# A change to a kernel

A Trainium2 kernel in Tile. Each change is traced through the code before it is run; then its result is given, and at the end why.

## The inputs

From the reference program:

~~~python
D_MODEL = 1024
BATCH = 1
SEQ = 256
DEPTH = 2
GRID_W = 64
CTX_LEN = 256
HEAD_DIM = 64
Q_BLOCK = 128
ROPE_THETA = 10000.0
EPS = 1e-6
N_EVEN = (DEPTH + 1) // 2
N_ODD = DEPTH // 2
A_WIDTH = D_MODEL // 2
A_GROUPS = A_WIDTH // HEAD_DIM
CHUNK = 128
B_HEADS = D_MODEL // (4 * HEAD_DIM)
B_WIDTH = B_HEADS * 2 * HEAD_DIM
E_SPLITS = (A_WIDTH, 2 * A_WIDTH, 2 * A_WIDTH + B_WIDTH, 2 * A_WIDTH + 2 * B_WIDTH)
E_IN = 2 * A_WIDTH + 3 * B_WIDTH
C_HEADS = (D_MODEL // 2) // HEAD_DIM
C_KV_HEADS = 2
C_GROUP = C_HEADS // C_KV_HEADS
C_WIDTH = C_HEADS * HEAD_DIM
C_KV_WIDTH = C_KV_HEADS * HEAD_DIM
D_WIDTH = D_MODEL // 2
D_BLOCKS = D_WIDTH // HEAD_DIM
CONV_W = 4
LRU_C = 8.0
O_SPLITS = (C_WIDTH, C_WIDTH + C_KV_WIDTH, C_WIDTH + 2 * C_KV_WIDTH, C_WIDTH + 2 * C_KV_WIDTH + D_WIDTH)
O_IN = C_WIDTH + 2 * C_KV_WIDTH + 2 * D_WIDTH
FFN_DIM = 2816
N_EXPERTS = 8
TOP_K = 2
kernel_name = 'hybrid_diffusion_gmlp_diffattn_gqa_rglru_moe'
~~~

The reference program's inputs, by name, type and shape:

~~~text
x: float32 [1, 256, 1024]
c: float32 [1, 1024]
ctx: float32 [1, 256, 1024]
c_ctx: float32 [1024]
w_mod: float32 [2, 1024, 6144]
b_mod: float32 [2, 6144]
norm_mix_g: float32 [2, 1024]
norm_ffn_g: float32 [2, 1024]
w_out: float32 [2, 1024, 1024]
e_w_in: float32 [1, 1024, 2560]
a_norm_g: float32 [1, 512]
a_ws: float32 [1, 8, 128, 128]
a_bs: float32 [1, 8, 128]
b_qnorm_g: float32 [1, 64]
b_knorm_g: float32 [1, 64]
b_lq1: float32 [1, 64]
b_lk1: float32 [1, 64]
b_lq2: float32 [1, 64]
b_lk2: float32 [1, 64]
b_subln_g: float32 [1, 128]
ffn_w1: float32 [1, 1024, 2816]
ffn_w3: float32 [1, 1024, 2816]
ffn_w2: float32 [1, 2816, 1024]
o_w_in: float32 [1, 1024, 1792]
c_qnorm_g: float32 [1, 64]
c_knorm_g: float32 [1, 64]
d_conv_w: float32 [1, 4, 512]
d_conv_b: float32 [1, 512]
d_wa: float32 [1, 2, 8, 64, 64]
d_ba: float32 [1, 2, 512]
d_wx: float32 [1, 2, 8, 64, 64]
d_bx: float32 [1, 2, 512]
d_lambda: float32 [1, 2, 512]
router_w: float32 [1, 1024, 8]
router_b: float32 [1, 8]
moe_w1: float32 [1, 8, 1024, 2816]
moe_w3: float32 [1, 8, 1024, 2816]
moe_w2: float32 [1, 8, 2816, 1024]
~~~

## The kernel

This version passes the check below. Parts that the changes do not touch are left out, as marked.

~~~python
import math
from collections import deque
from contextlib import ExitStack, nullcontext
import numpy as np
import concourse.bacc as bacc
import concourse.bass as bass
import concourse.tile as tile
from concourse import mybir
from concourse.bass_utils import run_bass_kernel_spmd
F32 = mybir.dt.float32
F32R = mybir.dt.float32r
I32 = mybir.dt.int32
# ... lines 13 to 17 left out
D = 1024
T = 256
FF = 2816
# ... lines 21 to 24 left out
C_ID, C_TRI, C_IOTA, C_IOTA2, C_COS, C_SIN, C_Z, C_Z1, C_LOW, C_E, C_CAP = 0, 128, 256, 384, 512, 640, 768, 832, 896, 960, 968
C_N = 976
GROUPS = (1, 5, 3, 3, 3, 2, 2, 2)
CAPS = tuple(32 * g for g in GROUPS)
BUNDLES = (
    (((0, 0),) * 4,),
    (tuple((1, g) for g in range(4)), ((1, 4), (2, 0), (2, 1), (2, 2))),
    (((5, 0), (5, 1), (6, 0), (6, 1)),),
# ... lines 33 to 41 stand in the diff
    c[:, C_ID:C_ID + 128] = np.eye(128)
    c[:, C_TRI:C_TRI + 128] = np.triu(np.ones((128, 128)), 1)
    c[:, C_IOTA:C_IOTA + 128] = np.arange(128)
    c[:, C_IOTA2:C_IOTA2 + 128] = np.arange(128) % 32
    half = 16
    freqs = np.float32(10000.0) ** (-np.arange(half, dtype=np.float32) / np.float32(half))
    t = np.arange(T)
    cos = np.zeros((T, 64), np.float32)
    sin = np.zeros((T, 64), np.float32)
# ... lines 51 to 69 left out
def layout(inputs):
    a = {n: np.ascontiguousarray(np.asarray(v)) for n, v in inputs.items()}
    wr = a["router_w"][0].reshape(8, 128, NE).transpose(1, 0, 2).reshape(128, 64)
    vec = np.concatenate([a[n].reshape(-1, 128).T for n, _ in SMALL] + [wr], axis=1)
# ... lines 74 to 77 left out
    gone = [n for n, _ in SMALL if n != "norm_ffn_g"] + ["router_w"]
    return {**{n: v for n, v in a.items() if n not in gone}, "vec": np.ascontiguousarray(vec), "brow": brow, "cst": shape_constants()}
FILL = dict(
    k0=((0, 6),), v0=((0, 8),), va0=((0, 7),), ua0=((0, 9), (0, 4), (0, 5)), out0=(),
# ... lines 82 to 85 left out
class Net:
    def __init__(self, tc, I, out):
        self.tc, self.nc, self.I, self.out = tc, tc.nc, I, out
# ... lines 89 to 91 left out
        self.ring = deque()
        self.eidx = None
        self.share = self.after = None
        self.tasks = []
        self.plan, self.pos = [], 0
    def spawn(self, gen, delay=0):
        task = [delay, gen]
        self.tasks.append(task)
        if delay <= 0:
            self.advance(task)
# ... lines 102 to 106 left out
    def pump(self, n=1):
        for _ in range(n):
# ... lines 109 to 112 left out
    def drain(self):
        while self.tasks:
            self.pump()
    def pool(self, name, bufs=1, **k):
        return self.tc.tile_pool(name=name, bufs=bufs, reuse_waits="tile", **k)
    def ps(self, name="ps"):
        return self.pp.tile([128, 512], F32, tag="ps", name=name)
    def row(self, name="row", dt=F32):
        return self.rp.tile([128, 512], dt, tag="row", name=name)
    def split(self, hi, lo, src):
        a = self.nc.scalar.activation(hi, src, AF.Copy)
        return a.ins, self.nc.vector.tensor_tensor(lo, src, hi, op=ALU.subtract).ins
    def extra_weights(self, pool, raw, split, last=None):
        if pool is None:
            self.ring = deque(x for x in self.ring if x[0] is self.wp)
            self.xw = None
        else:
            self.ring.extendleft([(pool, "raw", raw)] * raw)
            self.xw = (pool, raw, split)
        self.xend = 1 << 30 if last is None else 1 + max(i for i, w in enumerate(self.plan) if w["key"] == last)
    def wtile(self, kind, dt):
        if kind == "raw":
            pool, tag, bufs = self.ring[0]
            self.ring.rotate(-1)
            return pool.tile([128, 2048], dt, tag=tag, name="raw", bufs=bufs)
        more = 0 if self.xw is None else self.xw[2]
        i = self.cnt[kind] = self.cnt.get(kind, -1) + 1
        own = i % (2 + more) < 2
        return (self.wp if own else self.xw[0]).tile([128, 2048], dt, tag=kind, name=kind, bufs=2 if own else more)
    def plan_w(self, key, src, shape, split=True, late=False):
        parts = src if isinstance(src, list) else [(0, 128, src)]
        self.plan.append(dict(key=key, parts=parts, shape=shape, split=split, late=late, raw=None, hl=None))
    def ahead(self, raws=None, splits=None):
        more = self.xw or (None, 0, 0)
        raws = len(self.ring) if raws is None else raws
        splits = 1 + more[2] if splits is None else splits
        end = self.pos + raws if self.xw is None else min(self.pos + raws, self.xend)
        for w in self.plan[self.pos:end]:
            if w["late"] and self.eidx is None:
                break
            if w["raw"] is None:
                a, b = w["shape"]
                w["raw"] = self.wtile("raw", F32)[:, 0:a * b].rearrange("p (a b) -> p a b", a=a)
                for p0, p1, src in w["parts"]:
                    self.load = self.nc.sync.dma_start(w["raw"][p0:p1], src() if callable(src) else src)
            if w["split"] and splits > 0:
                splits -= 1
                if w["hl"] is None:
                    a, b = w["shape"]
                    hi, lo = (self.wtile(k, F32R)[:, 0:a * b].rearrange("p (a b) -> p a b", a=a) for k in ("whi", "wlo"))
                    nc, raw = self.nc, w["raw"]
                    nc.scalar.activation(hi, raw, AF.Copy)
                    n = 0 if self.share is None else int(self.share * b) // 32 * 32
                    nc.vector.tensor_tensor(lo[:, :, n:], raw[:, :, n:], hi[:, :, n:], op=ALU.subtract)
                    if n:
                        nc.gpsimd.tensor_tensor(lo[:, :, :n], raw[:, :, :n], hi[:, :, :n], op=ALU.subtract)
                    w["hl"] = (hi, lo)
    def W(self, key):
        w = self.plan[self.pos]
        assert w["key"] == key, (w["key"], key)
        self.ahead(None, 1 if w["split"] else 0)
        self.pos += 1
        self.last = w["raw"]
        return w["hl"] if w["split"] else w["raw"]
    def mm3(self, o, lh, ll, rh, rl, start, stop):
        mm = self.nc.tensor.matmul
        mm(o, lh, rh, start=start, stop=False)
        mm(o, lh, rl, start=False, stop=False)
        mm(o, ll, rh, start=False, stop=stop)
    def powm(self, out, ss, n):
        g = self.nc.gpsimd
        g.tensor_scalar(out, ss, 1.0 / n, EPS, op0=ALU.mult, op1=ALU.add)
        g.tensor_tensor(out, out, self.mhalf[:, 0:out.shape[-1]] if len(out.shape) == 2 else self.mhalf, op=ALU.pow)
    def setup(self):
        nc, I, es = self.nc, self.I, self.es
# ... lines 188 to 190 left out
        self.ring.extend([(self.wp, "raw", 3)] * 3)
        self.mp = es.enter_context(self.pool("small", bufs=2))
        self.dp = es.enter_context(self.pool("dram", space=bass.MemoryType.DRAM))
        self.pp = es.enter_context(self.pool("psum", bufs=8, space=PSUM))
        cp = self.cp
        vec = cp.tile([128, I["vec"].shape[1]], F32, name="vec")
        nc.sync.dma_start(vec, I["vec"])
        self.ahead(2, 0)
# ... lines 199 to 201 left out
        self.ident = cst[:, C_ID:C_ID + 128]
        X = self.xp.tile([128, 4, D], F32, name="X")
        self.X = X
# ... lines 205 to 212 left out
        self.rows = ExitStack()
        self.rp = self.rows.enter_context(self.pool("rows", bufs=11, side="right"))
        self.hs = ExitStack()
# ... lines 216 to 271 left out
        nc, I, cp, cst = self.nc, self.I, self.cp, self.cst
# ... lines 273 to 304 left out
    def mod_chunk(self, l, ci, delay=1):
        nc, I = self.nc, self.I
        s, half = ci // 2, ci % 2
        ps = self.ps("pmod")
        for h in range(2):
            raw = self.W(("mod", l, ci, h))
            for k in range(4):
                nc.tensor.matmul(ps[k * 32:k * 32 + 32], self.cv[:, h * 4 + k], raw[:, k], start=h == 0, stop=h == 1,
                                 tile_position=(0, 32 * k))
# ... lines 314 to 343 left out
    def mod_vec(self, p, l, ci, delay):
        v = self.nc.vector
        s, half = ci // 2, ci % 2
        acc = [p.tile([128, 512], F32, tag="macc", name="macc", bufs=4) for _ in range(1 if l == 1 and s > 1 else 2)]
# ... lines 348 to 403 left out
    def rms(self, b, scratch):
        nc = self.nc
        ss = self.mp.tile([128, 2], F32, tag="ss", name="ss", bufs=8)
# ... lines 407 to 416 left out
    def norm_T(self, l, which, b, xn, k4):
        nc = self.nc
        ks = slice(k4 * 4, k4 * 4 + 4)
# ... lines 420 to 424 left out
        pt = self.ps("ptn")
# ... lines 426 to 438 left out
    def norm_block(self, l, which, b, ready=None):
# ... lines 440 to 446 left out
    def until(self, cond):
        while not cond():
            self.pump()
# ... lines 450 to 453 left out
    def rows_half(self, key, h, ps, blocks, n, w=None):
        nk = 2048 // n
        hi, lo = self.W((key, h)) if w is None else w
        for k in range(nk):
            kk = h * nk + k
            for i, b in enumerate(blocks):
                bs = slice(b * 128, (b + 1) * 128)
# ... lines 461 to 466 left out
        ps = [self.ps() for _ in blocks]
# ... lines 468 to 470 left out
    def rows_pairs(self, key, done):
        w = [self.W((key, 0)), self.W((key, 1))]
        for p in range(2):
            ps = [self.ps() for _ in range(2)]
            for kk in range(8):
                hi, lo = w[kk // 4]
                for i in range(2):
                    bs = slice((p * 2 + i) * 128, (p * 2 + i + 1) * 128)
# ... lines 479 to 484 left out
    def head_norm_rope(self, ps, nh, tabs, b, perm=False):
# ... lines 486 to 488 left out
        ss = self.mp.tile([128, 8], F32, tag="hss", name="hss", bufs=4)[:, 0:nh]
# ... lines 490 to 492 left out
        nc.vector.tensor_reduce(ss, v3(t1), axis=AX.X, op=ALU.add)
        self.powm(rs, ss, 64)
        if perm:
            src = ps.rearrange("p (n g d) -> p n g d", n=2, d=64)
            dst = qn.rearrange("p (g n d) -> p n g d", n=2, d=64)
# ... lines 498 to 517 left out
        nc.scalar.activation(out, ps, AF.Copy, scale=0.5)
# ... lines 519 to 524 left out
        self.nc.vector.tensor_tensor(lo, ps, hi, op=ALU.subtract)
# ... lines 526 to 530 left out
    def out_proj(self, l, y_tile, yT, blocks, halves, gates, done):
        nc = self.nc
        order = [h * 4 + k for h in halves for k in range(4)]
# ... lines 534 to 539 left out
        def mm(kk, b, ps, w):
            bs = slice(b * 128, (b + 1) * 128)
            self.mm3(ps, yT[0][:, kk, bs], yT[1][:, kk, bs], w[0][:, kk % 4], w[1][:, kk % 4], kk == order[0], kk == order[-1])
        y_tile(order[0])
        y_tile(order[1])
        ps = [self.ps() for _ in blocks]
# ... lines 546 to 575 left out
    def attend0(self, b, h, po, qT, kT, v, yb):
# ... lines 577 to 579 left out
        Ps, ss = [], []
        for c in range(2):
# ... lines 582 to 584 left out
            P = self.row("P")
# ... lines 586 to 594 left out
        pt = self.ps("pt")
        for kb in range(nk // 128):
            nc.tensor.transpose(pt[:, kb * 128:(kb + 1) * 128], Ps[0][:, kb * 128:(kb + 1) * 128], self.ident)
        PT = self.row("PT")
# ... lines 599 to 612 left out
        nc.vector.tensor_tensor(v3(yb), v3(po), r4.unsqueeze(2).broadcast_to([128, 4, 128]), op=ALU.mult)
        nc.gpsimd.tensor_tensor(v3(yb), v3(yb), self.sub.unsqueeze(1).broadcast_to([128, 4, 128]), op=ALU.mult)
    def startup(self, mp):
        nc = self.nc
        X4 = range(4)
        with self.pool("start") as p:
# ... lines 619 to 621 left out
            def turn(b, xn):
                for k4 in range(2):
# ... lines 624 to 626 left out
                    dst = xT[:, k4 * 4:k4 * 4 + 4, b * 128:(b + 1) * 128]
# ... lines 628 to 632 left out
            def modulate(k4):
                ks = slice(k4 * 4, k4 * 4 + 4)
# ... lines 635 to 638 left out
                for k in range(k4 * 4, k4 * 4 + 4):
# ... lines 640 to 643 left out
                    last = self.split(self.hT[0][:, k], self.hT[1][:, k], t)
# ... lines 645 to 658 left out
            last = modulate(0)
# ... lines 660 to 663 left out
            last = modulate(1)
# ... lines 665 to 669 left out
    def layer0_mixer(self):
        nc, I = self.nc, self.I
# ... lines 672 to 675 left out
        ps = self.startup(p)
        with self.pool("mix0b") as p:
# ... lines 678 to 683 left out
            ready = set()
# ... lines 685 to 705 left out
            def attention():
                while len(ready) < 8:
                    yield 1
                for b in X4:
                    po = self.ps("po")
# ... lines 711 to 714 left out
            gated = set()
            def va_block(b, ps):
# ... lines 717 to 719 left out
                ss = self.mp.tile([128, 1], F32, tag="ss", name="ss", bufs=8)
# ... lines 721 to 738 left out
            def gmlp():
                while len(gated) < 8:
                    yield 1
                for g2 in range(4):
                    pm = self.ps("pm")
                    for i in range(2):
                        g = g2 * 2 + i
                        gs = slice(g * 64, (g + 1) * 64)
                        o = pm[:, i * 256:(i + 1) * 256].rearrange("p (b d) -> p b d", b=4)
                        nc.tensor.matmul(o, wsT[:, g], vg[:, :, gs], start=True, stop=True)
                        bs = self.col[:, self.o_a_bs + g:self.o_a_bs + g + 1]
# ... lines 750 to 769 left out
    def plan_ffn(self):
        I = self.I
        last = FF // 256 - 1
# ... lines 773 to 783 left out
    def ffn0(self):
        nc = self.nc
        with self.pool("ffn") as p, self.pool("ffnw") as wx:
            Y = p.tile([128, 4, D], F32, name="Y")
            self.extra_weights(wx, 2, 0, ("ffn_w2", FF // 256 - 1))
            last = FF // 256 - 1
            def hidden(c):
# ... lines 791 to 794 left out
                po = {(f, m): self.ps("ph") for f in range(2) for m in range(2)} if c == 0 else {}
# ... lines 796 to 804 left out
                                po[f, m] = self.ps("ph")
# ... lines 806 to 818 left out
            def down(cs, gs):
                ws = [self.W(("ffn_w2", c)) for c in cs]
                steps = [(g, w, f) for g, w in zip(gs, ws) for f in range(2)]
                for b2 in range(2):
                    py = {(b, n): self.ps("py") for b in (0, 1) for n in (0, 1)}
                    for i, ((gh, gl), w, f) in enumerate(steps):
                        for b in range(2):
                            bs = slice((b2 * 2 + b) * 128, (b2 * 2 + b + 1) * 128)
# ... lines 827 to 861 left out
        for m, dst in enumerate((rs, ivs)):
# ... lines 863 to 905 left out
    def attend1(self, b, g, po, S, qT, kT, v, yr):
        nc = self.nc
        Ps = []
        for n in range(2):
# ... lines 910 to 912 left out
            P = self.row("P")
# ... lines 914 to 917 left out
        for n in range(2):
            pt = self.ps("pt")
            for kb in range(4):
                nc.tensor.transpose(pt[:, kb * 128:(kb + 1) * 128], Ps[n][:, kb * 128:(kb + 1) * 128], self.ident)
            PT = self.row("PT")
# ... lines 923 to 945 left out
    def layer1_mixer(self, p, yr):
        nc, I = self.nc, self.I
# ... lines 948 to 952 left out
        ready = self.ready
        with ExitStack() as es:
# ... lines 955 to 969 left out
            def q_block(b, ps):
# ... lines 971 to 973 left out
                for g in range(4):
                    nc.tensor.transpose(pt[:, g * 128:(g + 1) * 128], o[:, g * 128:(g + 1) * 128], self.ident)
                nc.scalar.activation(qT[:, :, b * 128:(b + 1) * 128], pt.rearrange("p (g t) -> p g t", g=4), AF.Copy)
                ready.add(("q", b))
            def q_proj():
                ps = self.rows_proj("q", range(2), 512)
                for b in range(2):
                    self.spawn(q_block(b, ps[b]), 2 * b)
            def kv_block(b, ps):
                nc.scalar.activation(v[:, b], ps[:, 128:256], AF.Copy)
# ... lines 984 to 986 left out
                nc.tensor.transpose(pt[:, 0:128], o, self.ident)
                nc.vector.tensor_copy(kT[:, b * 128:(b + 1) * 128], pt[:, 0:128])
                ready.add(("k", b))
            def kv_proj():
                hi, lo = self.W(("kv", 0))
                for pair in range(2):
                    self.until(lambda: {2 * pair, 2 * pair + 1} <= ready)
                    ps = [self.ps() for _ in range(2)]
                    for k in range(8):
                        for i in range(2):
                            bs = slice((pair * 2 + i) * 128, (pair * 2 + i + 1) * 128)
                            self.mm3(ps[i][:, 0:256], self.hT[0][:, k, bs], self.hT[1][:, k, bs], hi[:, k], lo[:, k], k == 0, k == 7)
                        if k % 2 == 1:
                            self.pump()
                        if k == 3 and pair == 0:
                            self.ahead()
                    for i in range(2):
                        self.spawn(kv_block(pair * 2 + i, ps[i]), 2 * i)
            def attention():
                while not all((n, b) in ready for n in "qk" for b in range(2 if n == "q" else 4)):
                    yield 1
                for b in range(2):
                    po = self.ps("po")
                    S = self.mp.tile([128, 8], F32, tag="ssum8", name="ssum8", bufs=2)
                    for g in range(4):
                        self.spawn(self.attend1(b, g, po, S, qT, kT, v, yr))
# ... lines 1013 to 1020 left out
            def xr_proj():
                for c in range(2):
                    hi, lo = self.W(("xr", c))
                    for f in range(2):
# ... lines 1025 to 1027 left out
                        for k in range(8):
# ... lines 1029 to 1031 left out
                            if k == 3 and f == 0:
                                self.ahead()
                        conv(t, ps)
                        self.spawn(self.lru_tile(t, bd, xd, rs, ivs, As), 5)
                        if t == 2:
                            self.spawn(attention())
            def gate_tile(t, ps):
                yield from self.gelu(gate[:, t], ps)
                ready.add(("gate", t))
            def gate_proj():
                for c in range(2):
                    hi, lo = self.W(("g", c))
                    for f in range(2):
                        cs = slice(f * 128, (f + 1) * 128)
                        ps = self.ps()
                        for k in range(8):
# ... lines 1048 to 1050 left out
                            if k == 3 and f == 0:
                                self.ahead()
                        self.spawn(gate_tile(c * 2 + f, ps[:, 0:256]))
# ... lines 1054 to 1056 left out
            self.spawn(self.lru(R, rs, ivs, As, gate, yr))
            xr_proj()
            gate_proj()
            self.hs.close()
            self.drain()
    def moe_consts(self, p):
        nc, v = self.nc, self.nc.vector
        AB = p.tile([128, 2, 8], F32, name="AB")
        self.BA = p.tile([128, 2, D], F32, tag="xt", name="BA", bufs=1)
        for i in range(2):
            self.mod_wide(None, 1, 3 + i, out=self.BA[:, i], col=AB[:, i])
        for half in range(2):
            gr = self.row("gr")
# ... lines 1070 to 1079 left out
        v.tensor_reduce(sb, wb.rearrange("p k e -> p e k"), axis=AX.X, op=ALU.add)
# ... lines 1081 to 1083 left out
        self.ss = p.tile([128, 2, 2], F32, name="ssr")
# ... lines 1085 to 1088 left out
    def ranks(self, t, out, x, n):
        v = self.nc.vector
        m = x.shape[1]
# ... lines 1092 to 1096 left out
        v.tensor_tensor(eq, a, b, op=ALU.is_equal)
        v.tensor_tensor(eq, eq, low.unsqueeze(1).broadcast_to([128, m, n, n]), op=ALU.mult)
        v.tensor_tensor(gt, gt, eq, op=ALU.add)
        v.tensor_reduce(out, gt, axis=AX.X, op=ALU.add)
    def moe_norm(self, b, c):
        nc, v = self.nc, self.nc.vector
        cs = slice(c * 512, (c + 1) * 512)
        x, hr = self.X[:, b], self.X[:, 2 + b]
        B2, A2 = self.BA[:, 0], self.BA[:, 1]
        nc.scalar.activation(self.row("sq"), x[:, cs], AF.Square, accum_out=self.ss[:, b, c:c + 1])
        if c:
            rs = self.mp.tile([128, 1], F32, tag="rs", name="rs", bufs=8)
            nc.gpsimd.tensor_tensor(rs, self.ss[:, b, 0:1], self.ss[:, b, 1:2], op=ALU.add)
            self.powm(rs, rs, D)
        yield 1 if c else 3 + b
        pt = self.ps("pth")
        for k in range(4):
            nc.tensor.transpose(pt[:, k * 128:(k + 1) * 128], x[:, (c * 4 + k) * 128:(c * 4 + k + 1) * 128], self.ident)
        xT = self.row("xT")
        nc.scalar.activation(xT, pt, AF.Copy)
        (v if c else nc.gpsimd).tensor_tensor(hr[:, cs], x[:, cs], A2[:, cs], op=ALU.mult)
# ... lines 1118 to 1126 left out
            nc.tensor.matmul(pl, xT[:, k * 128:(k + 1) * 128], self.wrA[:, c * 4 + k], start=c + k == 0, stop=c * 4 + k == 7)
        if c:
            v.scalar_tensor_tensor(self.lg[:, b], pl, rs, self.lb, op0=ALU.mult, op1=ALU.add)
            rank = self.rt.tile([128, 1, 8], F32, name=f"rank{b}")
            self.ranks(self.rt, rank, self.lg[:, b:b + 1], 8)
            last = v.tensor_scalar(self.V[:, 4 + b], rank[:, 0], 1.5, None, op0=ALU.is_lt)
            with self.tc.issue_after(last.ins):
# ... lines 1134 to 1145 stand in the diff
        nc.tensor.matmul(pc[:, 16:24], self.ones, sel[:, 0], start=True, stop=False)
        nc.tensor.matmul(pc[:, 16:24], tri, sel[:, 1], start=False, stop=True)
        nc.tensor.matmul(pc[:, 0:8], self.ones, sel[:, 0], start=True, stop=False)
        nc.tensor.matmul(pc[:, 0:8], self.ones, sel[:, 1], start=False, stop=True)
        v.tensor_copy(V[:, 1:4], pc[:, 0:24].rearrange("p (a e) -> p a e", a=3))
        self.slot = p.tile([128, 2, 8], F32, name="slot")
        S = p.tile([128, 8, 8], F32, name="S")
        def slots(r, src):
            v.scalar_tensor_tensor(self.slot[:, :, r], src[:, 2:4, r], 1.0, src[:, 4:6, r], op0=ALU.add, op1=ALU.mult)
            v.tensor_scalar(self.slot[:, :, r], self.slot[:, :, r], -1.0, None, op0=ALU.add)
# ... lines 1156 to 1160 left out
        R = p.tile([128, 7, 7], F32, tag="eq8", name="R", bufs=1)
        v.tensor_tensor(R, rk.broadcast_to([128, 7, 7]), cst[:, C_E:C_E + 7].unsqueeze(2).broadcast_to([128, 7, 7]), op=ALU.is_equal)
        def order(n, dst, src):
            VR = self.row("VR")[:, 0:n * 49].rearrange("p (n a b) -> p n a b", n=n, a=7)
            v.tensor_tensor(VR, src[:, :, 1:8].unsqueeze(2).broadcast_to([128, n, 7, 7]), R.unsqueeze(1).broadcast_to([128, n, 7, 7]), op=ALU.mult)
            v.tensor_copy(dst[:, :, 0:1], src[:, :, 0:1])
            v.tensor_reduce(dst[:, :, 1:8], VR, axis=AX.X, op=ALU.add)
        order(6, S[:, 0:6], V)
# ... lines 1169 to 1174 left out
        v.tensor_reduce(over[:, 0:1], over, axis=AX.X, op=ALU.max)
# ... lines 1176 to 1179 left out
        b8 = lambda a: a.unsqueeze(2).broadcast_to([128, 2, 8])
        v.tensor_reduce(mx, lg, axis=AX.X, op=ALU.max)
        v.tensor_tensor(lg, lg, b8(mx), op=ALU.subtract)
        nc.scalar.activation(lg, lg, AF.Exp)
        v.tensor_tensor(lg, lg, sel, op=ALU.mult)
        v.tensor_reduce(mx, lg, axis=AX.X, op=ALU.add)
        v.reciprocal(mx, mx)
# ... lines 1187 to 1199 stand in the diff
        with self.tc.issue_after(self.after) if self.after is not None else nullcontext():
# ... lines 1201 to 1248 stand in the diff
            return w[:, rows, cols].rearrange("o (k p) f -> p (o k) f", p=128)
        return src
    @staticmethod
    def moe_steps(order):
        return [(b, order[:i].count(b)) for i, b in enumerate(order)]
    @staticmethod
    def moe_phases(n):
# ... lines 1256 to 1263 left out
    def experts_of(bundle):
        return sorted({r for quad in bundle for r, _ in quad})
    def plan_moe(self, tag, bundles, order):
        steps = self.moe_steps(order)
        for kind, t, m in self.moe_phases(len(steps)):
            bundle = bundles[steps[t][0]]
            c0, n = CHUNKS[steps[t][1]]
            for i in range(4 if kind == "up" else n // 256):
                for r in self.experts_of(bundle):
                    if kind == "up":
                        src = self.moe_src(("moe_w1", "moe_w3")[m], r, slice(i * 256, (i + 1) * 256), slice(c0, c0 + n))
                        self.plan_w((tag, kind, t, m, i, r), src, (2, n), False, r > 0)
# ... lines 1276 to 1295 stand in the diff
            m = min(n // 2, 512)
            return [slice(c, c + m) for c in range(0, n, m)]
        def places(quad, n):
            return n // 8 if is_alone(quad) else 128
        def product(bundle, quad, out, lhs, w, cs, first, last):
            n = cs.stop - cs.start
            if len(self.experts_of(bundle)) == 1:
                mm(out[:, 0:n], lhs, w[quad[0][0]][:, cs], start=first, stop=last)
                return
            for s, (r, _) in enumerate(quad):
                ss = slice(s * 32, s * 32 + 32)
                mm(out[ss, 0:n], lhs[:, ss], w[r][:, cs], start=first, stop=last, tile_position=(0, s * 32))
        def product_alone(out, lhs, w, n, first, last):
            for s in range(n // 256):
                mm(out[s * 32:s * 32 + 32, 0:256], lhs, w[:, s * 256:(s + 1) * 256], start=first, stop=last, tile_position=(0, s * 32))
        def up(t, m):
            b, c = steps[t]
            n = CHUNKS[c][1]
            bundle = bundles[b]
            ph = [[self.ps("ph") for _ in parts(quad, n)] for quad in bundle]
            for i in range(4):
                w = {r: self.W((tag, "up", t, m, i, r)) for r in self.experts_of(bundle)}
                for k in range(2):
                    kk = i * 2 + k
                    wk = {r: x[:, k] for r, x in w.items()}
                    for q, quad in enumerate(bundle):
                        lhs = ready[b][q][0][:, kk]
                        if is_alone(quad):
                            product_alone(ph[q][0], lhs, wk[quad[0][0]], n, kk == 0, kk == 7)
                        else:
                            for h, cs in enumerate(parts(quad, n)):
                                product(bundle, quad, ph[q][h], lhs, wk, cs, kk == 0, kk == 7)
# ... lines 1328 to 1334 stand in the diff
                    s, o = st[t][q][h][ps, 0:wd], ph[q][h][ps, 0:wd]
                    if m == 0:
                        nc.scalar.activation(s, o, AF.Silu)
                    else:
                        v.tensor_tensor(s, s, o, op=ALU.mult)
        def turn(t):
            b, c = steps[t]
            n = CHUNKS[c][1]
            hid = []
            for q, quad in enumerate(bundles[b]):
                g = p.tile([128, 8, 128], F32, tag="gt", name="gt", bufs=2)
                m = places(quad, n)
                for h, cs in enumerate(parts(quad, n)):
                    pt = self.ps("ptg")
                    nf = (cs.stop - cs.start) // 128
                    for f in range(nf):
                        nc.tensor.transpose(pt[:, f * m:(f + 1) * m], st[t][q][h][0:m, f * 128:(f + 1) * 128], self.ident[0:m, 0:m])
                    dst = g[:, h * nf:(h + 1) * nf, 0:m]
                    src = pt[:, 0:nf * m].rearrange("p (f t) -> p f t", f=nf)
                    if h:
                        v.tensor_copy(dst, src)
                    else:
                        nc.scalar.activation(dst, src, AF.Copy)
                    yield 1
                hid.append(g)
            st[t] = hid
        def gated(b, q, y, cs, ps=slice(0, 128)):
            gs = ready[b][q][2]
            return v.scalar_tensor_tensor(y[0], y[1], gs[ps], self.G2[ps, cs], op0=ALU.mult, op1=ALU.mult)
        def scatter(b, ys, h):
            for b2 in range(2):
                po = self.ps("po")
                for q, y in enumerate(ys):
                    PT = ready[b][q][1][:, b2]
                    for i, x in enumerate(y):
                        one = PT if x.dtype == F32R else PT.bitcast(F32)
                        mm(po, one, x, start=q + i == 0, stop=q + 1 == len(ys) and i + 1 == len(y))
# ... lines 1372 to 1393 stand in the diff
                ys = []
                for q in range(len(bundle)):
                    y = acc[b][q][:, cs]
                    gated(b, q, (y, y), cs)
                    hi, lo = self.row("yh", F32R), self.row("yl", F32R)
                    self.split(hi, lo, y)
                    ys.append((hi, lo))
                yield 2
                yield from scatter(b, ys, h)
        def down(t, final):
            b, c = steps[t]
            n = CHUNKS[c][1]
            bundle = bundles[b]
            py = [[self.ps("py") for _ in parts(quad, D)] for quad in bundle]
            ni = n // 256
            for i in range(ni):
                w = {r: self.W((tag, "down", t, 0, i, r)) for r in self.experts_of(bundle)}
                for hs in ((0,), (1,)) if i == ni - 1 else ((0, 1),):
                    for f in range(2):
# ... lines 1413 to 1415 left out
                        for q, quad in enumerate(bundle):
                            g = st[t][q]
                            if is_alone(quad):
                                if 0 in hs:
                                    s = ff // 2 * 32
                                    product_alone(py[q][0], g[:, ff % 2, s:s + 32], wf[quad[0][0]], D, a, z)
                            else:
                                for h in hs:
                                    product(bundle, quad, py[q][h], g[:, ff], wf, parts(quad, D)[h], a, z)
                            self.pump()
                self.ahead()
            if final:
# ... lines 1428 to 1434 stand in the diff
                    y, o = acc[b][q][:, cs], py[q][h][:, 0:cs.stop - cs.start]
                    if c == 0:
                        nc.scalar.activation(y, o, AF.Copy)
# ... lines 1438 to 1463 stand in the diff
            else:
                self.until(lambda: not isinstance(st[t][0], list))
                if t == n - 1:
                    self.spawn(finish(b))
                py = down(t, t == n - 1)
                if t == n - 1:
                    self.drain()
                    for _ in end(b, py):
                        pass
                elif c == len(CHUNKS) - 1 and t < n - 1:
                    self.spawn(finish(b))
        self.drain()
    def moe(self, gp):
        nc = self.nc
# ... lines 1478 to 1514 stand in the diff
                cs = slice(m * 512, (m + 1) * 512)
                self.nc.sync.dma_start(self.out[0, b * 128:(b + 1) * 128, cs], self.X[:, b, cs])
    def build(self):
        nc, I = self.nc, self.I
        w = I["e_w_in"][0]
        self.plan_mod((0, 0))
        self.plan_rows("q0", w[:, 1024:1536], 512)
        q1 = self.plan.pop()
        self.plan_mod((0, 2), (0, 1), (0, 3))
        self.plan.append(q1)
        for nm, c0 in (("k0", 1536), ("v0", 2048), ("va0", 512), ("ua0", 0)):
# ... lines 1526 to 1530 left out
        self.plan_in1()
        self.plan_out(1, (1, 0))
        self.plan_moe(0, BUNDLES, ORDER)
        self.setup()
        self.ready0, self.ready = set(), set()
        with ExitStack() as self.es2:
            ya, yb = self.layer0_mixer()
            self.layer0_out(ya, yb)
# ... lines 1539 to 1544 stand in the diff
            with self.pool("moea") as p, self.pool("ga1") as gp, self.pool("moew") as wx:
                self.pa = p
                self.rows.close()
                self.rp = self.rows.enter_context(self.pool("rows1", bufs=7, side="right"))
                with self.pool("yT1", side="right") as yp1:
                    yT = [yp1.tile([128, 8, 256], F32R, name="y1" + s) for s in "hl"]
                    self.extra_weights(wx, EXTRA, 0)
                    self.share = 0.5
                    G = self.mod_wide(gp, 1, 2)
                    self.moe_consts(p)
                    def y_tile(t):
                        if t < 4:
                            pt = self.ps()[:, 0:256]
                            for b in range(2):
                                nc.tensor.transpose(pt[:, b * 128:(b + 1) * 128], yr[b][:, t * 128:(t + 1) * 128], self.ident)
# ... lines 1560 to 1562 left out
                    self.out_proj(1, y_tile, yT, range(2), (1, 0), G, lambda b, c: self.spawn(self.moe_norm(b, c)))
                    self.drain()
                self.rows.close()
                self.rp = yp
# ... lines 1567 to 1570 left out
def kernel(**inputs):
    arrs = layout(inputs)
    nc = bacc.Bacc("TRN2", target_bir_lowering=False, num_devices=1)
    I = {n: nc.dram_tensor(f"in_{n}_dram", a.shape, mybir.dt.from_np(a.dtype), kind="ExternalInput").ap() for n, a in arrs.items()}
    out = nc.dram_tensor("out_0_dram", (1, T, D), F32, kind="ExternalOutput").ap()
# ... lines 1576 to 1579 left out
~~~

## The check

Each version is built for the chip and then run in the instruction-level simulator with its race detector on. The run must end, and the outputs must be finite and agree with the reference within bounds. A version can fail by a data race, a semaphore race, a deadlock, NaN or inf, wrong values, a read of memory that it has not written, or a refusal by the build. The simulator fills memory that was never written with NaN and refuses most reads of bytes that still belong to an earlier tile. Tile gives a tile its slot at its first write; tiles of one tag take their slots in the order in which the code first writes them, while other ready work may be reordered; a deadlock over slots is found when the kernel is built. The race detector takes semaphore waits and drains, with what follows from them, as order. Queue order serves between TensorE's matmuls and transposes, except in the row-tile case below; on another engine it does not order a compute instruction's write after an earlier compute instruction's read, whatever the distance. It also counts as data races, when nothing orders them, two engines on one PSUM bank and 32-partition quadrant, reads included; two matmuls from different row tiles of one tiling mode into one bank and quadrant; and two Pool instructions in which different Q7 cores both read or both write the same 16 partitions, the cores being counted from each operand's start partition. A wait on an engine's compute instruction covers its earlier compute instructions. Most reads of SBUF or PSUM bytes last written under another tensor's name are refused, padding included.

## Change 1, to the kernel above

~~~diff
--- before.py
+++ after.py
@@ -33,9 +33,10 @@
     (((3, 0), (3, 1), (3, 2), (4, 0)), ((4, 1), (4, 2), (7, 0), (7, 1))),
 )
 LEFT = (7, 3, 5, 3, 1, 2, 1, 1)
-EXTRA = 6
+EXTRA = 5
 CHUNKS = ((0, 1024), (1024, 1024), (2048, 768))
-ORDER = (0, 0, 1, 2, 0, 1, 2, 1, 2, 3, 3, 3)
+ORDER = (0, 3, 1, 0, 3, 1, 2, 2, 1, 3, 2, 0)
+GATHERS = ((3,), (1, 2))
 LRU_GROUPS = ((0, 1), (2, 3))
 def shape_constants():
     c = np.zeros((128, C_N), np.float32)
@@ -1134,12 +1135,16 @@
                 for h in range(2):
                     hs = slice(h * 512, (h + 1) * 512)
                     v.scalar_tensor_tensor(hr[:, hs], hr[:, hs], rs, B2[:, hs], op0=ALU.mult, op1=ALU.add)
+            if b == 0:
+                self.hd = self.dp.tile([T, D], F32, name="dramh")
+            nc.scalar.dma_start(self.hd[b * 128:(b + 1) * 128], hr)
     def route(self, p, t, first):
         nc, v = self.nc, self.nc.vector
         cst = self.cst
         lg, V = self.lg, self.V
         gate = t.tile([128, 2, 8], F32, name="gate")
         sel = V[:, 4:6]
+        self.gate_s = None
         tri = cst[:, C_TRI:C_TRI + 128]
         pc = self.ps()
         nc.tensor.matmul(pc[:, 8:16], tri, sel[:, 0], start=True, stop=True)
@@ -1187,13 +1192,14 @@
         v.tensor_tensor(gate, lg, b8(mx), op=ALU.mult)
         order(2, S[:, 6:8], gate)
         self.gate_s = S[:, 6:8]
-    def dispatch(self, p, quad, X, out):
+    def dispatch(self, p, quads, Xs, outs, done=None):
         nc, v = self.nc, self.nc.vector
-        alone = quad[0] == quad[1]
-        P = p.tile([128, 2, 128], F32R, tag="P1h", name="P1h", bufs=2)
+        alone = quads[0][0] == quads[0][1]
+        width = 128 * len(quads)
+        P = [self.row("P", F32R)[:, 0:width] for _ in range(2)]
         runs = []
-        for s, (r, g) in enumerate(quad):
-            if runs and runs[-1][0] == r:
+        for s, (r, g) in enumerate(x for quad in quads for x in quad):
+            if runs and runs[-1][0] == r and (alone or runs[-1][1] + runs[-1][3] == 32 * g) and 32 * s % 128:
                 runs[-1][3] += 32
             else:
                 runs.append([r, 32 * g, 32 * s, 32])
@@ -1201,48 +1207,50 @@
             for r, base, c, n in runs:
                 iota = self.cst[:, (C_IOTA2 if alone else C_IOTA):][:, 0:n]
                 for b in range(2):
-                    v.tensor_scalar(P[:, b, c:c + n], iota, float(base), self.slot[:, b, r:r + 1], op0=ALU.add, op1=ALU.is_equal)
+                    v.tensor_scalar(P[b][:, c:c + n], iota, float(base), self.slot[:, b, r:r + 1], op0=ALU.add, op1=ALU.is_equal)
         yield 1
-        rows = []
-        for m in range(2):
+        n = 32 if alone else width
+        each = min(8, 512 // n)
+        for k0 in range(0, 8, each):
             pg = self.ps("pg")
-            for i, (src, b) in enumerate(((self.hh, 0), (self.hl, 0), (self.hh, 1), (self.hl, 1))):
-                nc.tensor.matmul(pg, P[:, b], src[:, b, m * 512:(m + 1) * 512], start=i == 0, stop=i == 3)
-            g = self.row("g")
-            if m:
-                v.tensor_copy(g, pg)
+            for k in range(each):
+                o = pg[:, k * n:(k + 1) * n]
+                ks = slice((k0 + k) * 128, (k0 + k + 1) * 128)
+                for i, (src, b) in enumerate(((self.hh, 0), (self.hl, 0), (self.hh, 1), (self.hl, 1))):
+                    nc.tensor.matmul(o, src[:, b, ks], P[b][:, 0:n], start=i == 0, stop=i == 3)
+            m = n // len(quads)
+            for q, X in enumerate(Xs):
+                dst = X[:, k0:k0 + each]
+                src = pg[:, 0:each * n].rearrange("p (k t) -> p k t", k=each)[:, :, q * m:(q + 1) * m]
+                if (k0 // each + q) % 2:
+                    v.tensor_copy(dst, src)
+                else:
+                    nc.scalar.activation(dst, src, AF.Copy)
+            yield 1
+        if done is not None:
+            done()
+        while self.gate_s is None:
+            yield 1
+        for q, (quad, X, out) in enumerate(zip(quads, Xs, outs)):
+            pt = self.ps("ptd")
+            qs = slice(q * 128, (q + 1) * 128)
+            for b in range(2):
+                nc.tensor.transpose(pt[:, b * 128:(b + 1) * 128], P[b][:, qs].bitcast(F32), self.ident)
+            for b in range(2):
+                nc.tensor.matmul(pt[:, 256:264], P[b][:, qs].bitcast(F32), self.gate_s[:, b], start=b == 0, stop=b == 1)
+            PT = p.tile([128, 2, 128], F32R, tag="PT1h", name="PT1h", bufs=6)
+            gs = p.tile([128, 1], F32, tag="gs", name="gs", bufs=6)
+            v.tensor_copy(PT, pt[:, 0:256].rearrange("p (b t) -> p b t", b=2))
+            if len({r for r, _ in quad}) == 1:
+                after = v.tensor_copy(gs, pt[:, 256 + quad[0][0]:257 + quad[0][0]])
             else:
-                nc.scalar.activation(g, pg, AF.Copy)
-            rows.append(g)
-        yield 1
-        for m in range(2):
-            pg = self.ps("pgt")
-            for k in range(4):
-                nc.tensor.transpose(pg[:, k * 128:(k + 1) * 128], rows[m][:, k * 128:(k + 1) * 128], self.ident)
-            dst = X[:, m * 4:m * 4 + 4]
-            src = pg.rearrange("p (k t) -> p k t", k=4)[:, :, 0:dst.shape[2]]
-            if m:
-                v.tensor_copy(dst, src)
-            else:
-                nc.scalar.activation(dst, src, AF.Copy)
-        yield 1
-        pt = self.ps("ptd")
-        for b in range(2):
-            nc.tensor.transpose(pt[:, b * 128:(b + 1) * 128], P[:, b].bitcast(F32), self.ident)
-        for b in range(2):
-            nc.tensor.matmul(pt[:, 256:264], P[:, b].bitcast(F32), self.gate_s[:, b], start=b == 0, stop=b == 1)
-        PT = p.tile([128, 2, 128], F32R, tag="PT1h", name="PT1h", bufs=6)
-        gs = p.tile([128, 1], F32, tag="gs", name="gs", bufs=6)
-        v.tensor_copy(PT, pt[:, 0:256].rearrange("p (b t) -> p b t", b=2))
-        if len(runs) == 1:
-            after = v.tensor_copy(gs, pt[:, 256 + runs[0][0]:257 + runs[0][0]])
-        else:
-            for s, (r, _) in enumerate(quad):
-                ss = slice(s * 32, s * 32 + 32)
-                after = v.tensor_copy(gs[ss], pt[ss, 256 + r:257 + r])
-        if self.after is None:
-            self.after = after.ins
-        out.append((X, PT, gs))
+                for s, (r, _) in enumerate(quad):
+                    ss = slice(s * 32, s * 32 + 32)
+                    after = v.tensor_copy(gs[ss], pt[ss, 256 + r:257 + r])
+            if self.after is None:
+                self.after = after.ins
+            out.append((X, PT, gs))
+            yield 1
     def moe_src(self, nm, r, rows, cols):
         def src():
             w = self.I[nm][0, 0:1] if r == 0 else self.I[nm][0, bass.ds(self.eidx[r], 1)]
@@ -1276,20 +1284,13 @@
                     else:
                         src = self.moe_src("moe_w2", r, slice(c0 + i * 256, c0 + (i + 1) * 256), slice(0, D))
                         self.plan_w((tag, kind, t, m, i, r), src, (2, D), False, r > 0)
-    def experts(self, p, tag, bundles, order, started=None):
+    def experts(self, p, tag, bundles, order, ready):
         nc, v = self.nc, self.nc.vector
         mm = nc.tensor.matmul
         steps = self.moe_steps(order)
-        ready = {0: started} if started is not None else {}
         acc, st = {}, {}
         def is_alone(quad):
             return quad[0] == quad[1]
-        def start(b):
-            ready[b] = []
-            n = len(bundles[b])
-            X = self.pa.tile([128, n, 8, 128], F32, tag="xt" if n > 1 else "xq", name="xt", bufs=1)
-            for q, quad in enumerate(bundles[b]):
-                self.spawn(self.dispatch(p, quad, X[:, q], ready[b]))
         def parts(quad, n):
             if is_alone(quad):
                 return [slice(0, 256)]
@@ -1328,7 +1329,7 @@
                         self.pump()
                 self.ahead()
             if m == 0:
-                st[t] = [[p.tile([128, 512], F32, tag="silu", name="silu", bufs=4) for _ in x] for x in ph]
+                st[t] = [[self.yp.tile([128, 512], F32, tag="row", name="silu") for _ in x] for x in ph]
             for q, quad in enumerate(bundle):
                 for h, cs in enumerate(parts(quad, n)):
                     ps, wd = slice(0, places(quad, n)), cs.stop - cs.start
@@ -1372,22 +1373,24 @@
                 x = self.X[:, b2, h * 512:(h + 1) * 512]
                 v.tensor_tensor(x, x, po, op=ALU.add)
                 yield 1
+        def scatter_alone(PT, y):
+            for b2 in range(2):
+                for h in range(2):
+                    po = self.ps("po")
+                    for i in range(2):
+                        ss = slice((2 * h + i) * 32, (2 * h + i) * 32 + 32)
+                        mm(po[:, i * 256:(i + 1) * 256], PT[ss, b2].bitcast(F32), y[ss], start=True, stop=True, tile_position=(ss.start, 0))
+                    x = self.X[:, b2, h * 512:(h + 1) * 512]
+                    v.tensor_tensor(x, x, po, op=ALU.add)
+                yield 1
         def finish(b):
             bundle = bundles[b]
             for q, quad in enumerate(bundle):
                 if is_alone(quad):
-                    y, PT = acc[b][q], ready[b][q][1]
-                    for s in range(4):
-                        ss = slice(s * 32, s * 32 + 32)
-                        gated(b, q, (y[ss], y[ss]), slice(s * 256, s * 256 + 256), ss)
+                    y = acc[b][q]
+                    v.scalar_tensor_tensor(y, y, ready[b][q][2], self.G2q, op0=ALU.mult, op1=ALU.mult)
                     yield 2
-                    for b2 in range(2):
-                        for s in range(4):
-                            ss, cs = slice(s * 32, s * 32 + 32), slice(s * 256, s * 256 + 256)
-                            po = self.ps("po")[:, 0:256]
-                            mm(po, PT[ss, b2].bitcast(F32), y[ss], start=True, stop=True, tile_position=(s * 32, 0))
-                            v.tensor_tensor(self.X[:, b2, cs], self.X[:, b2, cs], po, op=ALU.add)
-                        yield 1
+                    yield from scatter_alone(ready[b][q][1], y)
                     return
             for h in range(2):
                 cs = slice(h * 512, h * 512 + 512)
@@ -1428,7 +1431,7 @@
                 return py
             if c == 0:
                 acc[b] = [p.tile([128, 256], F32, tag="yq", name="yacc", bufs=1) if is_alone(quad) else
-                          self.X[:, 2 + q] if b == 1 else p.tile([128, D], F32, tag="yacc", name="yacc", bufs=2)
+                          self.X[:, 2 + q] if b == 1 else p.tile([128, D], F32, tag="yacc", name="yacc", bufs=3)
                           for q, quad in enumerate(bundle)]
             for q, quad in enumerate(bundle):
                 for h, cs in enumerate(parts(quad, D)):
@@ -1438,26 +1441,25 @@
                     else:
                         v.tensor_tensor(y, y, o, op=ALU.add)
         def end(b, py):
+            if is_alone(bundles[b][0]):
+                y = p.tile([128, 256], F32, tag="yq", name="yend", bufs=1)
+                v.scalar_tensor_tensor(y, py[0][0][:, 0:256], ready[b][0][2], self.G2q, op0=ALU.mult, op1=ALU.mult)
+                yield from scatter_alone(ready[b][0][1], y)
+                return
             for h in range(2):
                 cs = slice(h * 512, h * 512 + 512)
                 ys = []
                 for q in range(len(py)):
-                    y = p.tile([128, 512], F32, tag="silu", name="yend", bufs=4)
+                    y = self.yp.tile([128, 512], F32, tag="row", name="yend")
                     gated(b, q, (y, py[q][h]), cs)
                     ys.append((y,))
                 yield from scatter(b, ys, h)
-        def begin(i):
-            if i < len(steps) and steps[i][1] == 0 and steps[i][0] not in ready:
-                start(steps[i][0])
-        begin(0)
         n = len(steps)
         for kind, t, m in self.moe_phases(n):
             b, c = steps[t]
             if kind == "up":
                 if m == 0:
-                    if c == 0:
-                        self.until(lambda: len(ready[b]) == len(bundles[b]))
-                    begin(t + 1)
+                    self.until(lambda: len(ready[b]) == len(bundles[b]))
                 up(t, m)
                 if m == 1:
                     self.spawn(turn(t), 1)
@@ -1478,37 +1480,65 @@
         self.ring.extendleft([(self.wp, kind, 2) for kind in ("whi", "wlo") for _ in range(2)])
         self.ahead()
         with self.pool("moeb") as p:
-            self.hh = p.tile([128, 2, D], F32R, name="hh")
-            self.hl = p.tile([128, 2, D], F32R, name="hl")
-            for b in range(2):
-                nc.scalar.activation(self.hh[:, b], self.X[:, 2 + b], AF.Copy)
-                for h in range(2):
-                    hs = slice(h * 512, (h + 1) * 512)
-                    last = (nc.vector if b else nc.gpsimd).tensor_tensor(self.hl[:, b, hs], self.X[:, 2 + b, hs], self.hh[:, b, hs].bitcast(F32), op=ALU.subtract)
-            zero = []
+            self.split_rows(p)
+            ready = {b: [] for b in range(len(BUNDLES))}
             def gate2():
                 yield 16
                 self.G2, = self.mod_wide(gp, 1, 5)
+                self.G2q = self.pa.tile([128, 256], F32, name="G2q")
+                for i in range(4):
+                    ss = slice(i * 32, i * 32 + 32)
+                    nc.gpsimd.tensor_copy(self.G2q[ss], self.G2[ss, i * 256:(i + 1) * 256])
             def first():
                 X = self.pa.tile([128, 8, 32], F32, tag="xa", name="xa")
-                self.spawn(self.dispatch(p, BUNDLES[0][0], X, zero))
+                self.spawn(self.dispatch(p, BUNDLES[0], [X], [ready[0]]))
+            def gathered():
+                self.ring.extendleft([(p, "hl", 1), (p, "hh", 1)])
             with self.pool("route") as t:
                 self.route(self.pa, t, first)
+            self.ahead()
+            tiles = {}
+            for i, bs in enumerate(GATHERS):
+                for b in bs:
+                    n = len(BUNDLES[b])
+                    X = self.pa.tile([128, n, 8, 128], F32, tag="xq" if n == 1 else f"xt{i or ''}", name="xt", bufs=1)
+                    tiles[b] = [X[:, q] for q in range(n)]
+            def gathers():
+                for i, bs in enumerate(GATHERS):
+                    quads, Xs, outs = ([f(b, q) for b in bs for q in range(len(BUNDLES[b]))] for f in
+                                       (lambda b, q: BUNDLES[b][q], lambda b, q: tiles[b][q], lambda b, q: ready[b]))
+                    yield from self.dispatch(p, quads, Xs, outs, gathered if i == len(GATHERS) - 1 else None)
+            self.spawn(gathers())
             self.spawn(gate2())
-            self.ahead()
-            self.experts(p, 0, BUNDLES, ORDER, zero)
+            self.experts(p, 0, BUNDLES, ORDER, ready)
             self.store()
             any_over = nc.values_load(self.ints[0:1, 16:17], min_val=0, max_val=1)
             with self.tc.If(any_over > 0):
+                self.ring = deque(x for x in self.ring if x[0] is not p)
+                for b in range(2):
+                    nc.sync.dma_start(self.X[:, 2 + b], self.hd[b * 128:(b + 1) * 128])
+                self.split_rows(p)
                 for r in range(NE):
                     over = nc.values_load(self.ints[0:1, 8 + r:9 + r], min_val=0, max_val=1)
                     with self.tc.If(over > 0):
-                        bundles = (tuple(tuple((r, g + j) for j in range(4)) for g in range(GROUPS[r], GROUPS[r] + LEFT[r], 4)),)
+                        quads = tuple(tuple((r, g + j) for j in range(4)) for g in range(GROUPS[r], GROUPS[r] + LEFT[r], 4))
                         self.after = None
-                        self.plan_moe(1 + r, bundles, (0,) * 3)
-                        self.experts(p, 1 + r, bundles, (0,) * 3)
+                        ready = {0: []}
+                        X = self.pa.tile([128, len(quads), 8, 128], F32, tag="xt", name="xt", bufs=1)
+                        self.spawn(self.dispatch(p, quads, [X[:, q] for q in range(len(quads))], [ready[0] for _ in quads]))
+                        self.plan_moe(1 + r, (quads,), (0,) * 3)
+                        self.experts(p, 1 + r, (quads,), (0,) * 3, ready)
                 self.store()
             self.extra_weights(None, 0, 0)
+    def split_rows(self, p):
+        nc = self.nc
+        self.hh = p.tile([128, 2, D], F32R, tag="hh", name="hh", bufs=1)
+        self.hl = p.tile([128, 2, D], F32R, tag="hl", name="hl", bufs=1)
+        for b in range(2):
+            nc.scalar.activation(self.hh[:, b], self.X[:, 2 + b], AF.Copy)
+            for h in range(2):
+                hs = slice(h * 512, (h + 1) * 512)
+                (nc.vector if b else nc.gpsimd).tensor_tensor(self.hl[:, b, hs], self.X[:, 2 + b, hs], self.hh[:, b, hs].bitcast(F32), op=ALU.subtract)
     def store(self):
         for m in range(2):
             for b in range(2):
@@ -1539,6 +1569,7 @@
         self.ffn0()
         with self.pool("yr", bufs=4) as yp:
             yr = [yp.tile([128, 512], F32, tag="row", name="yr") for _ in range(4)]
+            self.yp = yp
             self.share = None
             with self.pool("mix1") as p:
                 self.layer1_mixer(p, yr)
~~~

### Trace

**Step 1. Inventory, in diff order.**
- Constants: `EXTRA` 6→5 (one 8 KiB raw buffer fewer), new `ORDER`, new `GATHERS`.
- `moe_norm`: `hr` is also stored to DRAM tile `hd`, one 128-row half per `b`.
- `route`: sets `self.gate_s = None` first.
- `dispatch`: takes several quads; `P` becomes two `row` tiles (F32R, width 128/256/384); the gather runs as `src.T @ P` straight into transposed layout; then `done`, a wait for `gate_s`, and per-quad `PT`/`gs`.
- `experts`: receives `ready`; `start`/`begin` go; silu and `yend` tiles move to `self.yp`, tag `row`, 4 slots.
- New `scatter_alone`: one PSUM bank per (b2, h), two K=32 matmuls into it.
- `finish`/`end`: the alone quad uses `G2q`; `yacc` goes 2→3.
- `moe`: `split_rows`, `G2q`, `gathered`, `gathers`, overflow reload from `hd`.
- `build`: `self.yp = yp`.

**Step 2. Space.** Per partition, roughly: `P1h` −2 KiB, silu −8, one raw −8; `yacc` +4, `xt1` (2 quads × 8 × 128 × 4) +8, `G2q` +1. The net is −5 KiB, so growth is not a concern.

**Step 3. `dispatch` shapes.** Alone: n = 32, each = min(8, 16) = 8, one trip, 256 columns, X is [128, 8, 32], m = 32. Bundle 3: width 256, each = 2, four trips of 512 columns, m = 128. Bundles 1 and 2: width 384, each = 1, eight trips. lhs is `src[:, b, ks]` [128 × 128] and rhs is `P[b][:, 0:n]`, both F32R. The output is X transposed, as the `up` code wants. Each column group runs start..stop before the next opens, so a later `start` clears bits only of finished groups. Runs break on `32 * s % 128` being 0, so n ≤ 128 fits `C_IOTA`. For alone, the single run has base 0 with `C_IOTA2`, repeating 0..31. Values hold.

**Step 4. Do the four `row` slots deadlock?** `first` holds two P tiles until `gate_s` exists. `order(6)` and `order(2)` take one `VR` each: 2 + 2 = 4, and each VR's reader follows it at once. `gathers` then takes P, P. Its advances: 1 for P, 4 gather trips, 2 quads = 7; then 1 + 8 + 3 = 12 for the second, 19 in all. The first is made by `spawn`. Waiting for `ready[0]` pumps about 2, and `up(0,0)` and `up(0,1)` pump 8 each, assuming one advance per pump (that code is left out). The total is near 19 before step 1. `up(1,0)` pumps 4 × 2 × 2 = 16 more before it allocates its four silu tiles, so both P tiles have their last readers in the code by then. The peak in between is 2 P + 2 P, and 2 P + 1 silu once `ready[0]` is filled.

**Step 5. `finish` against silu.** A two-quad `finish` takes `yh`, `yl` twice = 4 slots per h. Its yields are 2, 1, 1, 2, 1, 1, and any `up` pumps at least 8 before its silu allocation. `turn` of the next step has 4 yields for two quads. The order in `moe_phases` is left out, so full interleaving cannot be formed; no printed line gives a cycle.

**Step 6. The ring.** `gathered` runs after the last gather matmul is in the code. It prepends `(p,"hh",1)` and `(p,"hl",1)`. `wtile` takes [128, 2048] F32 in those tags, 8 KiB, the size of `hh` [128, 2, 1024]. The weight DMA writes before any read, and the slot waits for the gather matmuls. In the overflow branch these entries are filtered out and `split_rows` takes the tags again after a reload from `hd`, whose halves were both written in `moe_norm`.

**Step 7. `X[:, 2 + q]` as accumulator for bundle 1.** Its first write comes in a `down`, after the split and the `hd` store read the rows. The accesses are to one traced tile, and Tile's WAR tracking supplies the wait. `yacc`: bundle 3 needs 2 and bundle 2 needs 1, matching 3 slots.

**Step 8. `G2q`.** GpSimd `tensor_copy` reads `G2[ss, i*256:...]` and writes `G2q[ss]`, the same partitions in SBUF; i = 0..3 cover all 128. It is written after about 16 pumps, long before step 11's `finish(0)`. The operands `y`, scalar `gs`, `G2q` are [128, 256], [128, 1], [128, 256], legal on VectorE. In `end`, `py` is the only PSUM tensor input.

**Step 9. `scatter_alone`: are the two matmuls into one bank ordered?**
`po = self.ps("po")` stands outside `for i in range(2)`. By hand, b2 = 0, h = 0:
- i = 0: ss = 0..31, `mm(po[:, 0:256], PT[0:32, 0], y[0:32], ..., tile_position=(0, 0))`.
- i = 1: ss = 32..63, `mm(po[:, 256:512], PT[32:64, 0], y[32:64], ..., tile_position=(32, 0))`.

Both have K = 32 and M = 128, so they are row tiles 0 and 32 of one tiling mode. `po` is [128, 512] F32 = 2 KiB, exactly one bank, and both write quadrants 0–3 of it. For h = 1 the row tiles are 64 and 96, again in one bank. The last trip, b2 = 1, h = 1, has the same form.

Disjoint columns do not help. The Trainium skill's PSUM page states that different row tiles may not access one bank at the same time, that software must synchronise them, and that two such writes into one bank × quadrant raise the collision error.

Does anything order the pair? Both depend only on `y` (the VectorE multiply), `PT` and the bank's release, all of which come before i = 0. No instruction between them waits on the first matmul; the `tensor_tensor` on `po` comes after both. Tile gives two TensorE instructions queue order only, and queue order does not serve across row tiles.

The removed code took `po = self.ps("po")[:, 0:256]` inside the s loop, so each row tile had its own bank. That separation is gone.

**Step 10. Is the code reached, and what of its neighbours?** `ORDER` ends in 0, so t = 11 has b = 0. `self.spawn(finish(b))` runs `scatter_alone` on `acc[0][0]`, and `end` runs it again. Neither is under a condition. In the `dispatch` epilogue the matmuls span all 128 rows with no row tiling. `product_alone` uses `tile_position=(0, s*32)`, which are column tiles in disjoint quadrants, so it stays clean.

**Step 11. Weighing.** The unordered row-tile pair in `scatter_alone` is present on every schedule and is executed on every input. The shared `row` slots are the other risk, which would show at the build, but the pump counts give room. Numbers would probably be right in plain arithmetic, since the columns are disjoint and each group is a single start/stop. The forecast is that the build completes and the race detector reports two TensorE writes from row tiles 0 and 32 into one `po` bank.

Verdict before the run: it fails with a data race (chance of passing: 6 in 100).

### Result

The version deadlocked.

~~~text
DeadlockException: Deadlock detected!
Tile yh_10222 (needed by I-10224, InstActivation from kernel.py::124) is waiting for a slot of tag 'row' of pool 'yr' (bufs=4); all of that tag's slots are held by silu_10097, silu_10098, silu_10099, silu_10100.
Tile raw_10427 (needed by I-10428, InstDMACopy from kernel.py::158) is waiting for a slot of tag 'raw' (without tag= or offset=, a tile's tag is its name) of pool 'moew' (bufs=5); all of that tag's slots are held by raw_10181, raw_10215, raw_10343, raw_10385, raw_10419.
If the tiles on a line above must be live at the same time, raise bufs= for their tag or give some of them another tag.
  line 1607, in kernel: with tile.TileContext(nc) as tc:
~~~

## Trying a fix

The message says that `yh_10222` waits for a `row` slot of `yr` while four consecutive `silu` tiles hold all four. Four mean a two-quad step, and a two-quad `finish` pending beside one points to `finish(1)` after t = 8 beside t = 9. Likely `up(9, 0)` precedes `down(8)`, and `up(9, 1)` follows. Only `turn(9)` frees the silus; its `ptg` takes a `ps` slot after `finish`'s `po`, which needs `yh`: a cycle. The `raw_10427` stall follows. The line that set it off is the move of silu to `self.yp`. `finish` needs four slots itself, so delaying it is not enough; silu needs its own tag, paid for by one raw buffer. Separately, `scatter_alone` has the row-tile fault of step 9, which gets separate banks.

~~~diff
--- before.py
+++ after.py
@@ -34,5 +34,5 @@
 )
 LEFT = (7, 3, 5, 3, 1, 2, 1, 1)
-EXTRA = 5
+EXTRA = 4
 CHUNKS = ((0, 1024), (1024, 1024), (2048, 768))
 ORDER = (0, 3, 1, 0, 3, 1, 2, 2, 1, 3, 2, 0)
@@ -1330,5 +1330,5 @@
                 self.ahead()
             if m == 0:
-                st[t] = [[self.yp.tile([128, 512], F32, tag="row", name="silu") for _ in x] for x in ph]
+                st[t] = [[p.tile([128, 512], F32, tag="silu", name="silu", bufs=4) for _ in x] for x in ph]
             for q, quad in enumerate(bundle):
                 for h, cs in enumerate(parts(quad, n)):
@@ -1376,10 +1376,9 @@
         def scatter_alone(PT, y):
             for b2 in range(2):
-                for h in range(2):
-                    po = self.ps("po")
-                    for i in range(2):
-                        ss = slice((2 * h + i) * 32, (2 * h + i) * 32 + 32)
-                        mm(po[:, i * 256:(i + 1) * 256], PT[ss, b2].bitcast(F32), y[ss], start=True, stop=True, tile_position=(ss.start, 0))
-                    x = self.X[:, b2, h * 512:(h + 1) * 512]
+                for s in range(4):
+                    ss = slice(s * 32, s * 32 + 32)
+                    po = self.ps("po")[:, 0:256]
+                    mm(po, PT[ss, b2].bitcast(F32), y[ss], start=True, stop=True, tile_position=(s * 32, 0))
+                    x = self.X[:, b2, s * 256:(s + 1) * 256]
                     v.tensor_tensor(x, x, po, op=ALU.add)
                 yield 1
~~~

With silu under its own tag, `yh` and `yl` no longer wait for `turn(9)`, so the cycle is open. Silu costs 8 KiB and the dropped raw buffer returns 8 KiB, so the trace's net of about -5 KiB stands. One `po` per row tile gives each matmul its own bank. Left risks: the `hh`/`hl` slots reused for weights and retaken in the overflow branch, and the GpSimd copies into `G2q`, which start at partitions 32, 64 and 96. A pass is likelier than not. Chance of passing: 68 in 100.

The patched version passed the check.

The run confirms the three hunks together, in the simulator and not on a chip; none was tested alone. The patch cures the fault for the check. It gives up one raw buffer, silu's share of the `yr` slots, and the single bank per half in `scatter_alone`, which now takes eight adds where four stood. The phase order behind the cycle remains a guess at left-out lines. The claim that delaying `finish` is not enough rests on the same guess and was not tried. Nor must silu be the side that moves: a separate tag for `yh` and `yl` is another place to mend, also untried.

## Why change 1 failed

The deciding rule is that a tile waits while all slots of its tag are held, and that this is a deadlock where the holders' release itself waits for that tile. The message shows the wait of `yh_10222` on the four silu tiles. Before the change silu had a tag of its own, so no `finish` could wait for silu's slots.

The row-tile pair falls under a second rule, in the check: two matmuls from different row tiles of one tiling mode may not write one bank and quadrant unordered. The build stopped before it could be tested.

On a chip. The build stops while the instructions are being ordered, so no program exists and nothing reaches a chip.

The trace in hindsight. Step 5 went wrong. It says of `finish` that "any `up` pumps at least 8 before its silu allocation", which treats silu as coming after `yh`. Silu already live when `finish` starts was never counted. It then closed on "no printed line gives a cycle". `ORDER` shows bundle 1 ending at step 8 with two-quad step 9 next; silu lives from m = 0 until `turn`. Four live silu plus four `yh`/`yl` against `bufs=4` was enough to rank deadlock high.

Step 11's "the pump counts give room" falls with it: pumps let `finish` proceed but do not by themselves release silu. Its forecast that the build completes was wrong. Step 4's count covers the P tiles, `VR` and the one silu tile of step 0, not `yh` and `yl`.

Step 9 holds by the rules of the check and of the PSUM page, though no run tested it.

To carry over. When a change moves tiles into a tag that other tasks already use, or changes which tasks overlap on a tag, add up all tiles that can be live together, counting those whose last reader is coded later, and compare the sum with `bufs`. A sum above `bufs` only makes a tile wait; it is a deadlock where the release of the holders waits, directly or through another tag, for that tile.
